# A change to a kernel

A Trainium2 kernel in raw Bass. Each change is traced through the code before it is run; then its result is given, and at the end why.

## The inputs

From the reference program:

~~~python
D_MODEL = 2048
BATCH = 1
SEQ = 256
DEPTH = 2
D_CONV = 512
D_HGRN = 768
D_RET = 768
D_MIX = D_CONV + D_HGRN + D_RET
CONV_WIDTH = 31
HGRN_HEAD_DIM = 128
HGRN_HEADS = D_HGRN // HGRN_HEAD_DIM
RET_HEAD_DIM = 128
RET_HEADS = D_RET // RET_HEAD_DIM
CHUNK = 64
D_FF = 4 * D_MODEL
ROPE_BASE = 10000.0
LN_EPS = 1e-5
DEEPNORM_ALPHA = (2.0 * DEPTH) ** 0.25
DEEPNORM_BETA = (8.0 * DEPTH) ** -0.25
SPLITS = (D_CONV, D_CONV,
          D_HGRN, D_HGRN, D_HGRN, D_HGRN,
          D_RET, D_RET, D_RET, D_RET)
D_IN = sum(SPLITS)
HEAD_DIM = 128
GRID_W = 64
NA_HEADS = 6
NA_WIN_H = 8
NA_WIN_W = 16
DN_HEADS = 6
DN_CONV = 5
DN_CHUNK = 64
MEM_HEADS = 4
MEM_LEN = 256
DIFF_HEADS = 6
DIFF_VDIM = 2 * HEAD_DIM
Q_BLOCK = 128
ROPE_THETA = 10000.0
EPS = 1e-6
N_EVEN = (DEPTH + 1) // 2
N_ODD = DEPTH // 2
NA_W = NA_HEADS * HEAD_DIM
DN_W = DN_HEADS * HEAD_DIM
MEM_W = MEM_HEADS * HEAD_DIM
DIFF_W = DIFF_HEADS * DIFF_VDIM
MIX_W = NA_W + DN_W + MEM_W
def setup_inputs(seed=0):
    out = dict(first_inputs(seed))
    for name, value in second_inputs(seed + 1).items():
        if name != "x":
            out[name + "_2"] = value
    return out
def setup_inputs(seed=0):
    import zlib
    import numpy as np
    out = dict(_drawn_inputs(seed))
    spreads = {}
    factors = {'b_dw': 5.812,
     'conv_ln_g': 8.0,
     'conv_ln_b': 8.0,
     'hgrn_lb': 8.0,
     'hgrn_norm_g': 8.0,
     'ret_gn_g': 8.0,
     'ret_gn_b': 8.0,
     'mem_norm_g_2': 8.0,
     'na_q_norm_2': 8.0,
     'na_k_norm_2': 8.0,
     'na_rpb_2': 8.0,
     'dn_dt_bias_2': 8.0,
     'dn_out_norm_2': 3.271,
     'e_mem_q_norm_2': 8.0,
     'e_mem_k_norm_2': 8.0,
     'df_q_norm_2': 7.211,
     'df_k_norm_2': 8.0,
     'df_subln_2': 12.714,
     'o_mem_q_norm_2': 8.0,
     'o_mem_k_norm_2': 8.0}
    for name, (base, spread) in spreads.items():
        noise = np.random.default_rng([zlib.crc32(name.encode()), seed]).standard_normal(out[name].shape)
        drawn = base * np.exp(spread * noise) if base else spread * noise
        out[name] = __import__('jax').numpy.asarray(drawn.astype(out[name].dtype))
    for name, factor in factors.items():
        out[name] = (out[name] * factor).astype(out[name].dtype)
    return out
~~~

## The kernel

This version passes the check below. Parts that the changes do not touch are left out, as marked.

~~~python
import math
import numpy as np
import concourse.bass as bass
from concourse import mybir
F32 = mybir.dt.float32
F32R = mybir.dt.float32r
I32 = mybir.dt.int32
ACT = mybir.ActivationFunctionType
ALU = mybir.AluOpType
AX_X = mybir.AxisListType.X
P = 128
SEQ = 256
TT = SEQ // P
D = 2048
KT = D // P
NC = 512
# ... lines 17 to 28 left out
BLOCKS = 8
KB = KT // BLOCKS
AHEAD = 6
class Count:
# ... lines 33 to 41 left out
    def next(self, who, n=1):
        self.seen[who] = self.seen.get(who, self.first) + n
        return self.sem, self.seen[who]
# ... lines 45 to 79 left out
def set_up(nc, dram, out):
# ... lines 81 to 83 left out
    def sb(name, address, shape, dtype=F32):
        size = 4 * int(np.prod(shape[1:]))
        return nc.alloc_sbuf_tensor_at("sb_" + name, shape, dtype, offset=base + address)
# ... lines 87 to 91 left out
    k.sb, k.sb_small = sb, small
    K = 1024
# ... lines 94 to 100 left out
    k.scratch = 80 * K
    k.p0 = 112 * K
# ... lines 103 to 110 stand in the diff
    k.small, k.small_end = t0 + 2 * K, t0 + 4 * K
    k.stats = small("stats", [P, TT, D // NC, 6])
# ... lines 113 to 127 left out
    k.ps_unit = nc.alloc_psum_tensor("ps_unit", [P, 2, TT, NC], F32)
    k.ps = nc.alloc_psum_tensor("ps_mix", [P, 4, NC], F32)
    def count(*names):
        return (Count(nc.alloc_semaphore(name)) for name in names)
# ... lines 132 to 136 left out
    k.raw_ready = [nc.alloc_semaphore(f"raw_ready{j}") for j in range(BLOCKS)]
    k.hi_ready = nc.alloc_semaphore("hi_ready")
    k.lo_ready = nc.alloc_semaphore("lo_ready")
# ... lines 140 to 147 stand in the diff
    k.stats_units = 0
    k.consts_in, k.row_in, k.eps_set, k.turn_source = count("consts_in", "row_in", "eps_set", "turn_source")
    k.x_in = [Count(nc.alloc_semaphore(f"x_in{c}")) for c in range(D // NC)]
# ... lines 151 to 155 left out
def sp_units(sp, k, weights, units, column=0):
    first = k.block0["sp"]
    k.block0["sp"] += units * BLOCKS
    with sp.Fori(0, units // 2) as i:
        for s in range(2):
            sp_unit(sp, k, weights, 0, i * (2 * BLOCKS) + first, s, i * (2 * NC) + (column + s * NC))
def sp_first_units(sp, k, x, weights):
    w = weights.rearrange("(kt p) n -> p kt n", p=P)
    for c in range(CONV_UNITS * BLOCKS):
        j, at = c % BLOCKS, c // BLOCKS * NC
        if c % 2 == 0 and c // 2 < D // NC:
            cols = slice(c // 2 * NC, (c // 2 + 1) * NC)
# ... lines 168 to 177 left out
        kt = KB * j
# ... lines 179 to 186 left out
def act_split(act, k, b0, c):
    j = c % BLOCKS
    act.wait_ge(k.raw_ready[j], b0 * 2 + 16 * (c // BLOCKS + 1))
    k.nc.scalar.activation(k.w_hi[:, j], k.raw[:, j], ACT.Copy).then_inc(k.hi_ready, 1)
def dve_split(dve, k, b0, c):
    j = c % BLOCKS
    dve.wait_ge(k.hi_ready, b0 + (c + 1))
    k.nc.vector.tensor_tensor(k.w_lo[:, j], k.raw[:, j], k.w_hi[:, j].bitcast(F32), ALU.subtract).then_inc(k.lo_ready, 1)
def pe_block(pe, k, b0, c, hi, lo, tiles=range(TT)):
    s, j = c // BLOCKS % 2, c % BLOCKS
    if 0 in tiles:
        if j == 0:
            pe.wait_ge(k.evacuated, b0 + (c + BLOCKS))
        pe.wait_ge(k.lo_ready, b0 + (c + 1))
    for n in range(KB):
        kt = KB * j + n
        for t in tiles:
            tokens = slice(t * P, (t + 1) * P)
            acc = k.ps_unit[:, s, t, :]
# ... lines 206 to 214 left out
def seam_bank(k, n):
    t, c = SEAM_BANKS[n]
    part = slice(4 * c, 4 * c + 4), slice(t * P, (t + 1) * P)
    return k.ps[:, n % 4, :].rearrange("p (a s) -> p a s", a=4), k.a_hi[:, part[0], part[1]], k.a_lo[:, part[0], part[1]]
def pe_seam_bank(pe, k, tile, n):
    t, c = SEAM_BANKS[n]
    pe.wait_ge(*k.turn_source.next("pe"))
    if n >= 4:
        pe.wait_ge(*k.turn_lo.next("pe bank"))
    for x in range(4):
        last = k.nc.tensor.transpose(k.ps[:, n % 4, x * P:(x + 1) * P], tile(4 * c + x, t), k.ident)
# ... lines 226 to 231 left out
        last = pe_block(pe, k, b0, c0 + j, hi, lo, (0,))
# ... lines 233 to 238 left out
def pe_seam_first(pe, k, b0, tile):
# ... lines 240 to 253 left out
    k.turn_lo.next("pe bank", 4)
def act_seam_bank(act, k, n):
    bank, hi, _ = seam_bank(k, n)
    act.wait_ge(*k.turned.next("act"))
    k.nc.scalar.activation(hi, bank, ACT.Copy).then_inc(*k.turn_hi.up())
# ... lines 259 to 269 left out
def dve_seam_bank(dve, k, n):
    bank, hi, lo = seam_bank(k, n)
    dve.wait_ge(*k.turn_hi.next("dve"))
    k.nc.vector.tensor_tensor(lo, bank, hi.bitcast(F32), ALU.subtract).then_inc(*k.turn_lo.up())
def dve_seam(dve, k, b0, u, chunk, norm):
    c0 = (u + 1) * BLOCKS
    def statistics(t):
        cols = slice(chunk * NC, (chunk + 1) * NC)
# ... lines 278 to 282 left out
        ins = add_residual(k, x, k.ps_unit[:, u % 2, t], norm.scale)
# ... lines 284 to 286 left out
        else:
            ins.then_inc(k.evacuated, BLOCKS)
            dve.wait_ge(k.evacuated, b0 + (u + 3) * BLOCKS)
# ... lines 290 to 312 left out
class LayerNorm:
# ... lines 314 to 317 left out
    def columns(self, dve, k, tile, chunks):
# ... lines 319 to 323 left out
        parts = [(t, slice(c * NC, (c + 1) * NC)) for c in chunks for t in tiles]
        for t, cols in parts:
            last = v.scalar_tensor_tensor(k.x[:, t, cols], k.x[:, t, cols], k.mv[:, t, 0:1], k.gain[:, cols],
                                          ALU.subtract, ALU.mult)
# ... lines 328 to 335 left out
class RootMeanSquare:
# ... lines 337 to 343 left out
    def columns(self, dve, k, tile, chunks):
# ... lines 345 to 352 left out
        for c in chunks:
            cols = slice(c * NC, (c + 1) * NC)
# ... lines 355 to 376 left out
def pe_even_out(pe, k, mixed, tile):
# ... lines 378 to 380 left out
    for c in range((OUT_UNITS - 1) * BLOCKS):
        for g in {0: (0, 1, 2), 1: (3,), 2: (4,), 4: (5,), 5: (6, 7)}.get(c, ()):
            if g < EVEN_EARLY:
                if g >= 2:
                    pe.wait_ge(*k.turn_lo.next("pe bank"))
# ... lines 386 to 402 left out
def act_out_units(act, k, root):
    first = k.block0["act"]
    k.block0["act"] += OUT_UNITS * BLOCKS
    for c in range(AHEAD, OUT_UNITS * BLOCKS + SEAM - 1):
        act_split(act, k, first, c)
    act_seam(act, k, first, OUT_UNITS * BLOCKS, root)
def dve_out_units(dve, k, norm):
# ... lines 410 to 412 left out
    for u in range(OUT_UNITS - 1):
        for c in range(AHEAD, AHEAD + BLOCKS):
            if c == AHEAD + BLOCKS - 1:
                residual(dve, k, first, u, u, norm.scale)
            dve_split(dve, k, first, u * BLOCKS + c)
    last = OUT_UNITS - 1
    for c in range(AHEAD, BLOCKS + SEAM - 1):
        dve_split(dve, k, first, last * BLOCKS + c)
    dve_seam(dve, k, first, last, last, norm)
def pe_first_units(pe, k, tile):
# ... lines 423 to 430 left out
    k.turn_lo.next("pe bank", 4)
def pe_units(pe, k, units, tile=None):
# ... lines 433 to 443 left out
    if pairs:
        with pe.Fori(0, pairs) as i:
            for c in range(2 * BLOCKS):
                pe_block(pe, k, i * (2 * BLOCKS) + first, c, k.a_hi, k.a_lo)
def split_units(eng, k, who, split, units, take=None, last=False):
    first = k.block0[who]
    k.block0[who] += units * BLOCKS
    pairs = units // 2
    def pair(b0, i, ending):
        for s in range(2):
            for c in range(AHEAD, AHEAD + BLOCKS):
                if take and c == AHEAD + BLOCKS - 1:
# ... lines 456 to 459 left out
    if loops:
        with eng.Fori(0, loops) as i:
# ... lines 462 to 466 left out
class Meanwhile:
    def __init__(self, eng, k, who, block, units, take=None):
        self.eng, self.k, self.block, self.take = eng, k, block, take
        self.ahead = 0 if who == "pe" else AHEAD
        self.first = k.block0[who]
        k.block0[who] += units * BLOCKS
        self.done, self.blocks = 0, units * BLOCKS
# ... lines 474 to 491 left out
    def evacuated(self, units):
        return self.k.evacuated, 2 * BLOCKS + self.first + units * BLOCKS
def wait_unit(eng, k, b0, s):
    eng.wait_ge(k.block_done, b0 + (s + 2) * BLOCKS)
def act_take_proj(act, k, column=0):
    def take(b0, s, i):
        wait_unit(act, k, b0, s)
        k.nc.scalar.activation(k.proj[:, :, bass.ds(i * (2 * NC) + (column + s * NC), NC)], k.ps_unit[:, s],
                               ACT.Copy).then_inc(k.evacuated, BLOCKS)
# ... lines 501 to 509 left out
def residual(dve, k, b0, u, chunk, scale=None):
    wait_unit(dve, k, b0, u)
    cols = bass.ds(chunk * NC, NC)
    add_residual(k, k.x[:, :, cols], k.ps_unit[:, u % 2], scale).then_inc(k.evacuated, BLOCKS)
    dve.wait_ge(k.evacuated, b0 + (u + 3) * BLOCKS)
    for t in range(TT):
        last = k.nc.vector.bn_stats(k.stats[:, t, bass.ds(chunk, 1), :].rearrange("p c s -> p (c s)"), k.x[:, t, cols])
    last.then_inc(k.stats_ready, 1)
def pe_turn_bank(pe, k, tile, g, bank=None):
    if bank is None:
        pe.wait_ge(*k.turn_source.next("pe"))
        if g >= 4:
            pe.wait_ge(*k.turn_lo.next("pe bank"))
        bank = k.ps[:, g % 4, :]
    bank = bank.rearrange("p (a s) -> p a s", a=KB)
    for n in range(KB):
        for t in range(TT):
            last = k.nc.tensor.transpose(bank[:, n, t * P:(t + 1) * P], tile(KB * g + n, t), k.ident)
# ... lines 528 to 531 left out
def pe_turn_step(pe, k, tile, j):
# ... lines 533 to 535 left out
    if j == BLOCKS - 1:
        k.turn_lo.next("pe bank", 4)
def pe_turn_end(pe, k):
    pe.wait_ge(*k.turn_lo.next("pe", BLOCKS))
    k.turn_lo.next("pe bank", 4)
def act_turn_bank(act, k, g, bank=None):
    act.wait_ge(*k.turned.next("act"))
    bank = k.ps[:, g % 4, :] if bank is None else bank
    k.nc.scalar.activation(k.a_hi[:, KB * g:KB * (g + 1), :],
                           bank.rearrange("p (a s) -> p a s", a=KB), ACT.Copy).then_inc(*k.turn_hi.up())
# ... lines 546 to 548 left out
def dve_turn_bank(dve, k, g, bank=None):
    dve.wait_ge(*k.turn_hi.next("dve"))
    part = slice(KB * g, KB * (g + 1))
    bank = k.ps[:, g % 4, :] if bank is None else bank
    k.nc.vector.tensor_tensor(k.a_lo[:, part, :], bank.rearrange("p (a s) -> p a s", a=KB),
                              k.a_hi[:, part, :].bitcast(F32), ALU.subtract).then_inc(*k.turn_lo.up())
# ... lines 555 to 568 left out
def dve_layer_norm(dve, k, units, done, run=no_blocks, after=no_step):
# ... lines 570 to 573 left out
        last = v.bn_aggr(k.mv[:, t, :], k.stats[:, t].rearrange("p c s -> p (c s)"))
# ... lines 575 to 580 left out
    for c in range(D // NC):
        cols = slice(c * NC, (c + 1) * NC)
        for t in range(TT):
            last = v.scalar_tensor_tensor(k.x[:, t, cols], k.x[:, t, cols], k.mv[:, t, 0:1], k.gain[:, cols],
                                          ALU.subtract, ALU.mult)
# ... lines 586 to 600 left out
def act_scale_residual(act, k, j):
    t, c = divmod(j, D // NC)
    part = k.x[:, t, c * NC:(c + 1) * NC]
    ins = k.nc.scalar.activation(part, part, ACT.Copy, scale=ALPHA)
    if j == BLOCKS - 1:
# ... lines 606 to 611 stand in the diff
    w2_groups = w2.rearrange("(q kt p) n -> p q kt n", kt=KT, p=P)
    w1_rows = w1.rearrange("(kt p) n -> p kt n", p=P)
    with sp.Fori(0, FF_GROUPS) as q:
        b0 = q * (FF_UNITS * BLOCKS) + first
# ... lines 616 to 621 stand in the diff
                    src = w2_groups[:, bass.ds(q, 1), rows, (u - 4) * NC:(u - 3) * NC].rearrange("p q kt n -> p (q kt) n")
                sp.wait_ge(k.block_done, b0 + (u * BLOCKS + j + 1))
                sp.dma_start(k.raw[:, j], src).then_inc(k.raw_ready[j], 16)
def pe_feed_forward(pe, k, layer, tile, between=None, after=None):
# ... lines 626 to 640 stand in the diff
        for u in range(FF_UNITS):
            hi, lo = (k.a_hi, k.a_lo) if u < 4 else (k.f_hi, k.f_lo)
# ... lines 643 to 645 left out
            if after and g0 == FF_GROUPS - 1 and u == FF_UNITS - 1:
                pe_seam_last(pe, k, b0, u, hi, lo, after)
                continue
# ... lines 649 to 656 stand in the diff
                    between(u, j)
                pe_block(pe, k, b0, u * BLOCKS + j, hi, lo)
# ... lines 659 to 666 stand in the diff
    done = layer * FF_GROUPS * 4
    def group(q, between=None, root=None):
        b0 = q * (FF_UNITS * BLOCKS) + first
        n = q * 4 + done
        for u in range(FF_UNITS):
            for j in range(AHEAD, AHEAD + 4):
# ... lines 673 to 682 stand in the diff
                continue
            for j in range(AHEAD + 4, AHEAD + 8):
# ... lines 685 to 694 stand in the diff
    group(0, scale)
# ... lines 696 to 713 stand in the diff
    done = layer * FF_GROUPS * 4
    scaled = k.x_scaled.next("dve")
    if norm:
        k.stats_units += FF_GROUPS * OUT_UNITS
    def group(q, between=None, norm=None):
        b0 = q * (FF_UNITS * BLOCKS) + first
        n = q * 4 + done
        for u in range(FF_UNITS):
            for j in range(AHEAD, AHEAD + 4):
                dve_split(dve, k, b0, u * BLOCKS + j)
# ... lines 724 to 733 stand in the diff
                continue
            for j in range(AHEAD + 4, AHEAD + 8):
                if u >= 4 and j == AHEAD + 7:
                    if u == 4:
                        dve.wait_ge(*scaled)
                    residual(dve, k, b0, u, u - 4)
# ... lines 740 to 745 stand in the diff
CA, CG = 0, CONV_C
HQ, HF, HI, HG = (2 * CONV_C + n * HW for n in range(4))
# ... lines 748 to 759 left out
def first_buffers(k):
    K = 1024
# ... lines 762 to 784 left out
    k.mem_gain = k.sb("mem_gain", k.p0 + 48 * K, [P, D])
# ... lines 786 to 814 left out
def in_halves(buffer):
    return buffer[:].rearrange("p (x n) -> p x n", x=2)
def tile_of(halves, n):
    x, n = divmod(n, HEADS)
    return halves[:, x, n * P:(n + 1) * P]
def head_of(halves, h):
    x, h = divmod(h, HEADS // 2)
# ... lines 822 to 824 left out
def dve_positions(dve, k):
# ... lines 826 to 832 left out
        last = v.tensor_scalar(k.cos[:, t, :], k.inv_freq[:], k.pos_f[:, t:t + 1], None, ALU.mult)
# ... lines 834 to 837 left out
    step(v.tensor_scalar(k.turns[:], k.turns[:], near, None, ALU.subtract))
    first, second = 6.28125, 2029 / 2.0 ** 20
    for part in (first, second, 2 * math.pi - first - second):
# ... lines 841 to 867 left out
def act_conv(act, k, l, run):
    a = k.nc.scalar
    act.wait_ge(*run.evacuated(0))
# ... lines 871 to 881 left out
def pe_conv(pe, k, l, run):
    run(4)
    pe.wait_ge(*k.conv_rows_in.next("pe", 32))
    for c in range(4):
        last = k.nc.tensor.transpose(k.ps[:, 0, c * 32:(c + 1) * 32], k.conv_rows[:, c * P:(c + 1) * P],
                                     k.ident[0:CONV_W + 1, 0:CONV_W + 1])
    last.then_inc(*k.conv_weights.up())
    pe.wait_ge(*k.conv_gated.next("pe"))
    for c in range(4):
        for t in range(TT):
            last = k.nc.tensor.transpose(k.ps[:, 1 + c // 2, (c % 2) * SEQ + t * P:(c % 2) * SEQ + (t + 1) * P],
                                         k.proj[:, t, CA + c * P:CA + (c + 1) * P], k.ident)
# ... lines 894 to 900 left out
    for t in range(TT):
        for c in range(4):
            last = k.nc.tensor.transpose(k.ps[:, 1 + t, c * P:(c + 1) * P], k.conv_y[:, c, t * P:(t + 1) * P], k.ident)
    last.then_inc(*k.conv_back.up())
def dve_conv(dve, k, l, run):
# ... lines 906 to 917 left out
    sem, done = k.conv_tap.now()
# ... lines 919 to 935 left out
        last = v.bn_aggr(k.conv_mv[:, t, :], k.conv_stats[:, t, :])
# ... lines 937 to 939 left out
    for t in range(TT):
        v.scalar_tensor_tensor(k.proj[:, t, CA:CA + CONV_C], k.ps[:, 1 + t, :], k.conv_mv[:, t, 0:1], k.conv_gain[:],
                               ALU.subtract, ALU.mult).then_inc(*k.dve_step.up())
# ... lines 943 to 948 left out
        last = v.scalar_tensor_tensor(y, y, k.conv_rstd[:, t:t + 1], k.conv_shift[:], ALU.mult, ALU.add)
    last.then_inc(*k.conv_linear.up())
def hgrn_turn(k, at):
    for h in range(HEADS):
        for t in range(TT):
            last = k.nc.tensor.transpose(k.ps[:, h // 2, (h % 2) * SEQ + t * P:(h % 2) * SEQ + (t + 1) * P],
                                         k.proj[:, t, at + h * P:at + (h + 1) * P], k.ident)
    return last
def pe_hgrn_gates(pe, k, l, run):
# ... lines 958 to 963 left out
    pe.wait_ge(*run.evacuated(3))
    hgrn_turn(k, HF).then_inc(*k.h_fT.up())
def pe_hgrn(pe, k, l, run):
# ... lines 967 to 989 left out
    pe.wait_ge(*run.evacuated(5))
# ... lines 991 to 1027 left out
def act_hgrn(act, k, l, run):
    a = k.nc.scalar
    act.wait_ge(*run.evacuated(2))
# ... lines 1031 to 1038 left out
    act.wait_ge(*run.evacuated(6))
# ... lines 1040 to 1071 left out
def dve_hgrn_gates(dve, k, l, tap):
# ... lines 1073 to 1078 left out
    if tap == 22:
# ... lines 1080 to 1082 left out
        if l:
            dve.wait_ge(*k.h_lbT.next("dve"))
            step(v.tensor_copy(k.h_lb[:], k.ps[:, 3, 0:HEADS * DEPTH].rearrange("p (h n) -> p h n", h=HEADS)))
            v.tensor_tensor(delta, k.h_lb[:, :, 1], k.h_lb[:, :, 0], ALU.subtract).then_inc(*k.h_lb_log.up())
# ... lines 1087 to 1090 left out
    elif tap == 27:
        v.scalar_tensor_tensor(k.h_k, k.h_k, -1.0, in_halves(k.h_d1), ALU.mult, ALU.subtract).then_inc(*k.h_kx.up())
# ... lines 1093 to 1169 left out
        last = v.tensor_tensor(yt, yt, k.h_ms[:, t * HEADS:(t + 1) * HEADS].unsqueeze(2).to_broadcast([P, HEADS, HD]),
                               ALU.mult)
# ... lines 1172 to 1193 left out
        last = g.tensor_tensor(x2, x2, w1, ALU.add)
        step(last)
def pool_retention(pool, k, l):
# ... lines 1197 to 1199 left out
    pool.wait_ge(k.evacuated, 2 * BLOCKS + k.block0["pool"] + RV // NC * BLOCKS)
    pool_rotate(pool, k, RQ)
    pool.sem_inc(*k.r_roped.up())
    pool_rotate(pool, k, RK)
    pool.sem_inc(*k.r_key_roped.up())
# ... lines 1205 to 1208 left out
def pe_retention(pe, k, l, run):
    tensor = k.nc.tensor
    def turn(at, bank):
        for p in range(HEADS // 2):
            for x in range(2):
                for t in range(TT):
                    last = tensor.transpose(k.ps[:, (bank + p) % 4, x * SEQ + t * P:x * SEQ + (t + 1) * P],
                                            pairs_at(k.proj, at)(p)[:, t, x * HD:(x + 1) * HD], k.ident)
        return last
# ... lines 1218 to 1220 left out
    turn(RQ, 0).then_inc(*k.r_qT.up())
# ... lines 1222 to 1224 left out
    turn(RK, 3).then_inc(*k.r_kT.up())
# ... lines 1226 to 1238 left out
    pe.wait_ge(*run.evacuated((RG - HQ + NC - 1) // NC))
# ... lines 1240 to 1250 left out
def act_retention(act, k, l, run):
# ... lines 1252 to 1267 left out
    act.wait_ge(*run.evacuated(run.blocks // BLOCKS))
    a.activation(rg, rg, ACT.Silu).then_inc(*k.r_gate.up())
def dve_retention(dve, k, l, run):
# ... lines 1271 to 1288 left out
        last = v.bn_stats(k.r_stats[:, n, :], o[:, n, :])
    step(last)
    for n in range(TT * HEADS):
        last = v.bn_aggr(k.r_mv[:, n, :], k.r_stats[:, n, :])
# ... lines 1293 to 1303 left out
    dve.sem_inc(*k.turn_source.up(BLOCKS - HEADS // 2))
# ... lines 1305 to 1323 left out
DIRS = 2 * HEADS
# ... lines 1325 to 1335 left out
    K = 1024
# ... lines 1337 to 1461 left out
        last = k.nc.scalar.activation(junk[:, t, :], src[:, t, :], ACT.Square, accum_out=k.ss[:, t, 0:1])
# ... lines 1463 to 1471 left out
        last = v.bn_aggr(k.mv[:, t, :], k.stats[:, t].rearrange("p c s -> p (c s)"))
# ... lines 1473 to 1543 left out
    for kt in range(KT):
        k.nc.tensor.matmul(out, k.gw_hi[:, kt, :], k.a_hi[:, kt, :], start=kt == 0, stop=False)
        k.nc.tensor.matmul(out, k.gw_lo[:, kt, :], k.a_hi[:, kt, :], start=False, stop=False)
        last = k.nc.tensor.matmul(out, k.gw_hi[:, kt, :], k.a_lo[:, kt, :], start=False, stop=kt == KT - 1)
# ... lines 1548 to 1551 left out
        last = k.nc.tensor.transpose(k.ps[:, t, 0:DN_GATES], k.gate_rows[:, t * P:(t + 1) * P],
                                     k.ident[0:DN_GATES, 0:DN_GATES])
    last.then_inc(*k.gates_done.up())
def act_gate_split(act, k):
    act.wait_ge(*k.gw_in.next("act", 16))
    k.nc.scalar.activation(k.gw_hi[:], k.gw_raw[:], ACT.Copy).then_inc(*k.gw_hi_ready.up())
# ... lines 1558 to 1567 left out
def act_take_columns(act, k, columns):
    def take(b0, s, i):
        wait_unit(act, k, b0, s)
        at = columns[2 * i + s]
        k.nc.scalar.activation(k.proj[:, :, at:at + NC], k.ps_unit[:, s], ACT.Copy).then_inc(k.evacuated, BLOCKS)
    return take
def act_take_memory(act, k):
    def take(b0, s, i):
        wait_unit(act, k, b0, s)
        k.nc.scalar.activation(k.kv[:, :, bass.ds(i * (2 * NC) + s * NC, NC)], k.ps_unit[:, s],
                               ACT.Copy).then_inc(k.evacuated, BLOCKS)
    return take
def pe_attention(pe, k, maps, arrays, run=no_blocks, apart=0):
    tensor = k.nc.tensor
    _, att_e, att_t = arrays
    def turn(n):
        pe.wait_ge(*k.at_e.next("pe"))
        if n >= 1:
            pe.wait_ge(*k.at_c.next("pe free"))
        for t in range(TT):
            for kt in range(TT):
                last = tensor.transpose(k.ps[:, 2, kt * SEQ + t * P:kt * SEQ + (t + 1) * P],
                                        att_e[:, n % 2, t, kt * P:(kt + 1) * P], k.ident)
        last.then_inc(*k.at_t.up())
# ... lines 1592 to 1671 left out
    last = bias[:, :, :, GRID - 1:]
    return bass.AP(last.tensor, last.offset, [list(step) for step in last.ap[:-1]] + [[-1, GRID]])
# ... lines 1674 to 1723 left out
    part = k.head_ss[:, :, first:first + n]
    k.nc.scalar.activation(part, part, ACT.Sqrt, scale=1.0 / HD, bias=k.eps[:, 1:2]).then_inc(*k.heads_rooted.up())
def dve_divide(dve, k, first, n):
    dve.wait_ge(*k.heads_rooted.next("dve"))
    part = k.head_ss[:, :, first:first + n]
# ... lines 1729 to 1734 left out
def act_even_inputs(act, k, run):
# ... lines 1736 to 1739 left out
    act.wait_ge(*run.evacuated(0))
# ... lines 1741 to 1752 left out
    def keep(group, to):
        act.wait_ge(*k.dn_turned.next("act"))
        a.activation(to, k.ps[:, group % 4, :].rearrange("p (a s) -> p a s", a=2), ACT.Copy).then_inc(*k.dn_turn_kept.up())
    for part in range(3):
# ... lines 1757 to 1762 left out
        if part == 1:
            act.wait_ge(*run.evacuated(2))
# ... lines 1765 to 1776 left out
        last = a.activation(k.dn_sq[:, t, :], k.proj[:, t, DQ:DQ + 2 * HW], ACT.Square)
# ... lines 1778 to 1782 left out
    act.wait_ge(*run.evacuated(5))
# ... lines 1784 to 1788 left out
    act.wait_ge(*run.evacuated(7))
# ... lines 1790 to 1793 left out
def pe_even_inputs(pe, k, run):
# ... lines 1795 to 1801 left out
        last = tensor.transpose(k.ps[:, 3, c * DN_TAPS:(c + 1) * DN_TAPS], k.dn_rows[:, c * P:(c + 1) * P],
                                k.ident[0:DN_TAPS, 0:DN_TAPS])
    last.then_inc(*k.dn_wT.up())
    pe.wait_ge(*run.evacuated(0))
    run(1)
    groups = 0
    def turn(tile):
        nonlocal groups
        if groups >= 4:
            pe.wait_ge(*k.dn_turn_kept.next("pe"))
        for x in range(2):
            for y in range(2):
                last = tensor.transpose(k.ps[:, groups % 4, x * SEQ + y * P:x * SEQ + (y + 1) * P], tile(x, y), k.ident)
        last.then_inc(*k.dn_turned.up())
        groups += 1
    for part in range(3):
# ... lines 1818 to 1839 left out
    tensor.transpose(k.ps[:, 0, 0:4], k.gain_rows[:], k.ident[0:4, 0:4]).then_inc(*k.att_gainT.up())
    run.rest()
def dve_even_inputs(dve, k, run):
# ... lines 1843 to 1856 left out
    v.tensor_tensor(k.dn_beta[:], k.dn_x[:, :, 0:DIRS], k.dn_sp[:, :, 0:DIRS], ALU.subtract).then_inc(*k.dn_lnb.up())
# ... lines 1858 to 1865 left out
    sem, done = k.dn_tap.now()
    for part in range(3):
# ... lines 1868 to 1881 left out
        if part == 0:
            dve.wait_ge(*k.dn_cums.next("dve"))
            sums = k.ps[:, 3, 0:4 * DIRS].rearrange("p (t x n) -> p t x n", t=TT, x=2)
            v.tensor_copy(k.dn_cum[:], sums[:, :, 0, :])
            step(v.tensor_copy(k.dn_total[:], sums[:, :, 1, :]))
            v.tensor_tensor(k.dn_tail[:], k.dn_total[:], k.dn_cum[:], ALU.subtract).then_inc(*k.dn_cum_kept.up())
# ... lines 1888 to 1893 left out
        last = v.tensor_reduce(k.head_ss[:, t, 0:DIRS], k.dn_sq[:, t, :].rearrange("p (n e) -> p n e", n=DIRS), AX_X, ALU.add)
# ... lines 1895 to 1900 left out
        last = scale_heads(k, k.proj, DQ, DIRS, 0, t)
# ... lines 1902 to 1906 left out
        last = v.tensor_scalar(k.att_gain[:, n:n + 1], k.att_gain[:, n:n + 1], k.att_gain[:, n + 1:n + 2], HD ** -0.5,
                               ALU.mult, ALU.mult)
# ... lines 1909 to 1914 left out
        last = scale_heads(k, k.proj, MQ, MEM_HEADS, E_MQ, t)
# ... lines 1916 to 1941 left out
def pe_even_attention(pe, k):
    pe.wait_ge(*k.att_scaled.next("pe"))
    for n, (_, src, h, gain) in enumerate(even_pairs(k)):
        if n == 4:
            pe.wait_ge(k.evacuated, 2 * BLOCKS + k.block0["pe"])
# ... lines 1947 to 2010 left out
        last = g.tensor_tensor(gate, gate, k.dn_norm[:].unsqueeze(1).to_broadcast([P, HEADS, HD]), ALU.mult)
# ... lines 2012 to 2024 left out
def act_delta(act, k, run):
    a = k.nc.scalar
    for g in range(HEADS):
        act.wait_ge(*k.dn_qkT.next("act"))
        at = 2 * g % HEADS
        a.activation(k.dn_t[:, 2 * g // HEADS, at:at + 2, :], unit_banks(k)[:, g % 4, :].rearrange("p (a s) -> p a s", a=2),
                     ACT.Copy).then_inc(*k.dn_qkT_kept.up())
    for t in range(TT):
        act.wait_ge(*k.dn_rel.next("act"))
        a.activation(k.dn_dec[t][:], k.dn_dec[t][:], ACT.Exp).then_inc(*k.dn_decay.up())
        a.activation(k.dn_rows_t[:, t], k.ident.unsqueeze(1).to_broadcast([P, DIRS, P]), ACT.Copy).then_inc(*k.dn_unit.up())
    banks = 0
    inverse = (k.dn_inv, k.dn_inv2)
    for n, t in LEVEL_ORDER:
        if n < LEVELS - 1:
            for g in range(3):
                act.wait_ge(*k.dn_m_done.next("act"))
                a.activation(k.dn_m[:, 4 * g:4 * g + 4, :], bank_of(k, banks), ACT.Copy).then_inc(*k.dn_m_kept.up())
                banks += 1
            banks += 3
        if n > 0 and not turned_by_blocks(n):
            for g in range(3):
                act.wait_ge(*k.dn_it_done.next("act"))
                a.activation(inverse[t][:, 4 * g:4 * g + 4, :], bank_of(k, banks), ACT.Copy).then_inc(*k.dn_it_kept.up())
                banks += 1
    for d in range(2):
        act.wait_ge(*k.dn_s_done.next("act"))
        a.activation(k.dn_state[:, dirs(d), :], direction(unit_banks(k), d), ACT.Copy).then_inc(*k.dn_s_kept.up())
# ... lines 2053 to 2107 left out
    def group(count, kept, g, left, right, turn=False):
# ... lines 2109 to 2214 left out
        part = slice(4 * g, 4 * g + 4)
# ... lines 2216 to 2326 left out
        last = own.tensor_tensor(x2, x2, w1, ALU.add)
# ... lines 2328 to 2338 left out
def act_keep_turned(act, k, run, pairs, n):
    for p in range(n):
        act.wait_ge(*k.o_turned.next("act"))
        bank = (k.o_turn_kept.made - k.o_turn_kept.first) % 4
# ... lines 2343 to 2345 left out
def act_odd_attention(act, k, run):
    a = k.nc.scalar
    run(2)
    act.wait_ge(*run.evacuated(0))
# ... lines 2350 to 2361 left out
    act.wait_ge(*run.evacuated(3))
# ... lines 2363 to 2367 left out
    act.wait_ge(*run.evacuated(6))
# ... lines 2369 to 2403 left out
    act.wait_ge(*run.evacuated(12))
# ... lines 2405 to 2407 left out
def pe_turn_pairs(pe, k, run, pairs, n):
    for p in range(n):
# ... lines 2410 to 2412 left out
        for x in range(2):
            for t in range(TT):
                last = k.nc.tensor.transpose(k.ps[:, g % 4, x * SEQ + t * P:x * SEQ + (t + 1) * P],
                                             pairs(p)[:, t, x * HD:(x + 1) * HD], k.ident)
        last.then_inc(*k.o_turned.up())
        run(p % 2)
def pe_odd_attention(pe, k, run):
# ... lines 2420 to 2435 left out
    for n in range(HEADS + 2):
# ... lines 2437 to 2445 left out
        if 1 <= n <= HEADS:
# ... lines 2447 to 2449 left out
            for t in range(TT):
                for kt in range(TT):
                    last = tensor.transpose(k.ps[:, 2, kt * SEQ + t * P:kt * SEQ + (t + 1) * P],
                                            k.att_e[:, (n - 1) % 2, t, kt * P:(kt + 1) * P], k.ident)
            last.then_inc(*k.d_t.up())
        if n >= 2:
            h = n - 2
            if h == 0:
                pe.wait_ge(*run.evacuated(9))
# ... lines 2459 to 2469 left out
def dve_odd_attention(dve, k, run):
# ... lines 2471 to 2479 left out
        for n, (x, part) in enumerate(((0, 0), (1, 1), (1, 0), (0, 1))):
# ... lines 2481 to 2491 left out
        last = scale_heads(k, k.proj, MQ, MEM_HEADS, SS_MQ, t)
# ... lines 2493 to 2495 left out
        last = v.tensor_tensor(mem_q, mem_q, k.o_mem_gain[:].unsqueeze(1).to_broadcast([P, MEM_HEADS, HD]), ALU.mult)
    last.then_inc(*k.o_queries.up())
    dve.wait_ge(*k.o_lam_exp.next("dve"))
    step(v.tensor_tensor(k.lam[:, 2:3], k.lam[:, 0:1], k.lam[:, 1:2], ALU.subtract))
# ... lines 2500 to 2516 left out
    for n in range(HEADS + 2):
        run(2)
        if 1 <= n <= HEADS:
# ... lines 2520 to 2527 left out
            for t in range(TT):
                last = v.scalar_tensor_tensor(e0[:, t, :], e0[:, t, :], k.att_sum[:, m, t:t + 1], e1[:, t, :],
                                              ALU.mult, ALU.subtract)
# ... lines 2531 to 2546 left out
    for h in range(HEADS):
        if h % 2 == 0:
            dve.wait_ge(*k.o_gate_done.next("dve"))
        cols = slice(h * 2 * HD, (h + 1) * 2 * HD)
# ... lines 2551 to 2563 left out
FIRST_SUMS = DEPTH * (OUT_UNITS + FF_GROUPS * OUT_UNITS)
# ... lines 2565 to 2567 left out
def rows_tile(buffer):
    return lambda kt, t: buffer[:, t, kt * P:(kt + 1) * P]
def tokens(ap):
    return ap.rearrange("(t p) d -> p t d", p=P)
def two_blocks_kernel(nc, dram, out):
# ... lines 2573 to 2576 left out
    with nc.Block() as block:
        @block.sync
        def _(sp):
# ... lines 2580 to 2598 left out
            for c in range(OUT_UNITS):
                sp.wait_ge(k.stats_ready, FIRST_SUMS + OUT_UNITS + c + 1)
                cols = slice(c * NC, (c + 1) * NC)
                sp.dma_start(tokens(k.out[0])[:, :, cols], k.x[:, :, cols]).then_inc(*k.stored.up(16))
# ... lines 2603 to 2609 stand in the diff
                pool.dma_start(k.pos_i[:], d["positions"].rearrange("a (t p) -> p (a t)", p=P)).then_inc(*k.pos_in.up(16))
            pool.dma_start(k.inv_freq[:], d["c_inv_freq"][0].partition_broadcast(P)).then_inc(*k.pos_in.up(16))
            for l in range(DEPTH):
# ... lines 2613 to 2620 left out
                pool_rows(pool, k, d["ln2_g"][l], d["ln2_b"][l])
                if l == DEPTH - 1:
# ... lines 2623 to 2629 stand in the diff
                gates = d["e_w_in_2"][0].rearrange("(kt p) n -> p kt n", p=P)[:, :, W_GATES:W_GATES + DN_GATES]
                pool.dma_start(k.gw_raw[:], gates).then_inc(*k.gw_in.up(16))
# ... lines 2632 to 2640 left out
        def _(act):
            for c in range(AHEAD):
                act_split(act, k, 0, c)
                act_turn_bank(act, k, c)
            for g in range(AHEAD, BLOCKS):
# ... lines 2646 to 2682 left out
        def _(dve):
            dve.sem_inc(k.evacuated, 2 * BLOCKS)
            dve.sem_inc(k.f_lo_ready, 2)
            dve.wait_ge(*k.consts_in.next("dve", 16))
            for g in range(BLOCKS):
                if g % 2 == 0:
                    dve.wait_ge(*k.x_in[g // 2].next("dve", 16))
                    dve.sem_inc(*k.turn_source.up(2))
                if g < AHEAD:
# ... lines 2692 to 2708 left out
            dve_layer_norm(dve, k, FF_GROUPS * OUT_UNITS, k.normed, run)
# ... lines 2710 to 2725 left out
            dve_turn(dve, k)
            split_units(dve, k, "dve", dve_split, OUT_UNITS, dve_take_residual(dve, k), last=True)
# ... lines 2728 to 2734 stand in the diff
                    pe_first_units(pe, k, x_tile(k))
                else:
# ... lines 2737 to 2777 left out
~~~

## The check

Each version is built for the chip and then run in the instruction-level simulator with its race detector on. The run must end, and the outputs must be finite and agree with the reference within bounds. A version can fail by a data race, a semaphore race, a deadlock, NaN or inf, wrong values, a read of memory that it has not written, or a refusal by the build. The simulator fills memory that was never written with NaN and refuses most reads of bytes that still belong to an earlier tile.

## Change 1, to the kernel above

~~~diff
--- before.py
+++ after.py
@@ -103,8 +103,8 @@
     k.proj = sb("proj", k.p0, [P, TT, D_IN])
     k.f_hi = sb("f_hi", k.p0, [P, KT, SEQ], F32R)
     k.f_lo = sb("f_lo", k.p0 + 16 * K, [P, KT, SEQ], F32R)
-    k.relu = sb("relu", k.p0 + 32 * K, [P, 2, TT, NC])
-    k.relu2 = sb("relu2", k.p0 + 40 * K, [P, 2, TT, NC])
+    k.f_out = sb("f_out", k.p0 + 32 * K, [P, 2, TT * NC])
+    k.f_in = sb("f_in", k.p0 + 40 * K, [P, 2, TT * NC])
     t0 = 168 * K
     k.square = sb("square", t0, [P, 4, P])
     k.ident, k.tri, k.tri_t, k.ones = (k.square[:, n, :] for n in range(4))
@@ -140,8 +140,9 @@
     k.block_done = nc.alloc_semaphore("block_done")
     k.evacuated = nc.alloc_semaphore("evacuated")
     k.block0 = dict.fromkeys(("sp", "act", "dve", "pe", "pool"), 0)
+    k.f_moved_sp, k.f_moved_act, k.f_moved_pool = ([nc.alloc_semaphore(f"f_moved_{who}{u}") for u in range(2)]
+                                                   for who in ("sp", "act", "pool"))
     k.relu2_ready = nc.alloc_semaphore("relu2_ready")
-    k.f_turned = nc.alloc_semaphore("f_turned")
     k.f_lo_ready = nc.alloc_semaphore("f_lo_ready")
     k.f_hi_ready = nc.alloc_semaphore("f_hi_ready")
     k.stats_ready = nc.alloc_semaphore("stats_ready")
@@ -606,6 +607,16 @@
         ins.then_inc(*k.x_scaled.up())
 FF_GROUPS = D_FF // D
 FF_UNITS = 2 * (D // NC)
+SQ = 32
+SP_SQUARES, ACT_SQUARES, SQUARES = 4, 10, 16
+def moved_square(k, u, n):
+    a, b = divmod(n, 4)
+    part = TT * NC // 4
+    return k.f_in[b * SQ:(b + 1) * SQ, u % 2, a * part:(a + 1) * part],         k.f_out[a * SQ:(a + 1) * SQ, u % 2, b * part:(b + 1) * part]
+def feature_rows(k, u, t):
+    return k.f_out[:, u % 2, :].rearrange("p (a t m j) -> p t m a j", a=4, t=TT, m=4)[:, t]
+def feature_tokens(buffer, u, t):
+    return buffer[:, 4 * u:4 * u + 4, t * P:(t + 1) * P].rearrange("p m (a j) -> p m a j", a=4)
 def sp_feed_forward(sp, k, w1, w2):
     first = k.block0["sp"]
     k.block0["sp"] += FF_GROUPS * FF_UNITS * BLOCKS
@@ -616,6 +627,10 @@
         for u in range(FF_UNITS):
             for j in range(BLOCKS):
                 rows = slice(KB * j, KB * (j + 1))
+                if 2 <= u <= 5 and j == 0:
+                    sp.wait_ge(k.evacuated, b0 + (u + 1) * BLOCKS)
+                    for n in range(0, SP_SQUARES):
+                        sp.dma_start(*moved_square(k, u - 2, n)).then_inc(k.f_moved_sp[u % 2], 16)
                 if u < 4:
                     src = w1_rows[:, rows, bass.ds(q * D + u * NC, NC)]
                 else:
@@ -626,15 +641,6 @@
     first = k.block0["pe"]
     k.block0["pe"] += FF_GROUPS * FF_UNITS * BLOCKS
     done = layer * FF_GROUPS * 4
-    def turn(n, u):
-        pe.wait_ge(k.relu2_ready, n + (u + 3))
-        pe.wait_ge(k.f_lo_ready, n + (u + 1))
-        for kt in range(4):
-            bank = k.ps[:, 2 * (u % 2) + kt // 2, :].rearrange("p (a s) -> p a s", a=2)
-            for t in range(TT):
-                last = k.nc.tensor.transpose(bank[:, kt % 2, t * P:(t + 1) * P],
-                                             k.relu2[:, u % 2, t, kt * P:(kt + 1) * P], k.ident)
-        last.then_inc(k.f_turned, 1)
     def group(q, g0, between=None):
         b0 = q * (FF_UNITS * BLOCKS) + (first + g0 * FF_UNITS * BLOCKS)
         n = q * 4 + (done + g0 * 4)
@@ -649,8 +655,6 @@
             for j in range(BLOCKS):
                 if u == 4 and j == 0:
                     pe.wait_ge(k.f_lo_ready, n + 5)
-                if j == 4 and 1 <= u <= 4:
-                    turn(n, u - 1)
                 if u == 4 and j == 6:
                     pe.wait_ge(k.f_lo_ready, n + 6)
                 if between:
@@ -659,8 +663,6 @@
     group(0, 0)
     for q in range(1, FF_GROUPS):
         group(0, q, between if q == FF_GROUPS - 1 else None)
-def turned_unit(k, u):
-    return k.ps[:, 2 * (u % 2):2 * (u % 2) + 2, :].rearrange("p b (a s) -> p (b a) s", a=2)
 def act_feed_forward(act, k, layer, between=None, root=None):
     first = k.block0["act"]
     k.block0["act"] += FF_GROUPS * FF_UNITS * BLOCKS
@@ -673,10 +675,6 @@
                 act_split(act, k, b0, u * BLOCKS + j)
                 if between:
                     between(u, j - AHEAD)
-            if 1 <= u <= 4:
-                act.wait_ge(k.f_turned, n + (u + 2))
-                k.nc.scalar.activation(k.f_hi[:, 4 * (u - 1):4 * u, :], turned_unit(k, u - 1),
-                                       ACT.Copy).then_inc(k.f_hi_ready, 1)
             if root and u == FF_UNITS - 1:
                 act_split(act, k, b0, u * BLOCKS + AHEAD + 4)
                 act_seam(act, k, b0, FF_UNITS * BLOCKS, root)
@@ -685,10 +683,15 @@
                 act_split(act, k, b0, u * BLOCKS + j)
                 if between:
                     between(u, j - AHEAD)
+                if 1 <= u <= 4 and j == AHEAD + 4:
+                    act.wait_ge(k.relu2_ready, n + u)
+                    for t in range(TT):
+                        last = k.nc.scalar.activation(feature_tokens(k.f_hi, u - 1, t), feature_rows(k, u - 1, t), ACT.Copy)
+                    last.then_inc(k.f_hi_ready, 1)
             if u < 4:
-                wait_unit(act, k, b0, u)
-                act.wait_ge(k.relu2_ready, n + (u + 1))
-                k.nc.scalar.activation(k.relu[:, u % 2], k.ps_unit[:, u % 2], ACT.Relu).then_inc(k.evacuated, BLOCKS)
+                act.wait_ge(k.evacuated, b0 + (u + 3) * BLOCKS)
+                for piece in range(SP_SQUARES, ACT_SQUARES):
+                    act.dma_start(*moved_square(k, u, piece)).then_inc(k.f_moved_act[u % 2], 16)
     def scale(u, j):
         if u == 1:
             act_scale_residual(act, k, j)
@@ -696,18 +699,15 @@
     with act.Fori(1, FF_GROUPS - 1) as q:
         group(q)
     group(FF_GROUPS - 1, between, root)
-def pool_feed_forward(pool, k, layer):
+def pool_feed_forward(pool, k):
     first = k.block0["pool"]
     k.block0["pool"] += FF_GROUPS * FF_UNITS * BLOCKS
-    done = layer * FF_GROUPS * 4
-    with pool.Fori(0, FF_GROUPS) as q:
+    for q in range(FF_GROUPS):
         b0 = q * (FF_UNITS * BLOCKS) + first
-        n = q * 4 + done
         for u in range(4):
             pool.wait_ge(k.evacuated, b0 + (u + 3) * BLOCKS)
-            pool.wait_ge(k.f_turned, n + (u + 1))
-            k.nc.gpsimd.tensor_tensor(k.relu2[:, u % 2], k.relu[:, u % 2], k.relu[:, u % 2],
-                                      ALU.mult).then_inc(k.relu2_ready, 1)
+            for n in range(ACT_SQUARES, SQUARES):
+                pool.dma_start(*moved_square(k, u, n)).then_inc(k.f_moved_pool[u % 2], 16)
 def dve_feed_forward(dve, k, layer, between=None, norm=None):
     first = k.block0["dve"]
     k.block0["dve"] += FF_GROUPS * FF_UNITS * BLOCKS
@@ -724,10 +724,12 @@
                 if between:
                     between(u, j - AHEAD)
             if 1 <= u <= 4:
-                dve.wait_ge(k.f_hi_ready, n + u)
-                part = slice(4 * (u - 1), 4 * u)
-                k.nc.vector.tensor_tensor(k.f_lo[:, part, :], turned_unit(k, u - 1), k.f_hi[:, part, :].bitcast(F32),
-                                          ALU.subtract).then_inc(k.f_lo_ready, 1)
+                dve.wait_ge(k.f_moved_sp[(u - 1) % 2], q * (32 * SP_SQUARES) + (2 * layer * FF_GROUPS + (u + 1) // 2) * 16 * SP_SQUARES)
+                dve.wait_ge(k.f_moved_act[(u - 1) % 2], q * (32 * (ACT_SQUARES - SP_SQUARES)) + (2 * layer * FF_GROUPS + (u + 1) // 2) * 16 * (ACT_SQUARES - SP_SQUARES))
+                dve.wait_ge(k.f_moved_pool[(u - 1) % 2], q * (32 * (SQUARES - ACT_SQUARES)) + (2 * layer * FF_GROUPS + (u + 1) // 2) * 16 * (SQUARES - ACT_SQUARES))
+                sums = k.f_in[:, (u - 1) % 2, :]
+                k.nc.vector.scalar_tensor_tensor(k.f_out[:, (u - 1) % 2, :], sums, 0.0, sums, ALU.max, ALU.mult)\
+                    .then_inc(k.relu2_ready, 1)
             if norm and u == FF_UNITS - 1:
                 dve_split(dve, k, b0, u * BLOCKS + AHEAD + 4)
                 dve_seam(dve, k, b0, u, u - 4, norm)
@@ -740,6 +742,20 @@
                 dve_split(dve, k, b0, u * BLOCKS + j)
                 if between:
                     between(u, j - AHEAD)
+                if 1 <= u <= 4 and j == AHEAD + 4:
+                    dve.wait_ge(k.f_hi_ready, n + u)
+                    for t in range(TT):
+                        last = k.nc.vector.tensor_tensor(feature_tokens(k.f_lo, u - 1, t), feature_rows(k, u - 1, t),
+                                                         feature_tokens(k.f_hi, u - 1, t).bitcast(F32), ALU.subtract)
+                    last.then_inc(k.f_lo_ready, 1)
+            if u < 4:
+                wait_unit(dve, k, b0, u)
+                dve.wait_ge(k.f_lo_ready, n + (u + 1))
+                for t in range(TT):
+                    out = k.f_out[:, u % 2, :].rearrange("p (b t m j) -> p t b m j", b=4, t=TT, m=4)[:, t]
+                    sums = k.ps_unit[:, u % 2, t, :].rearrange("p (m b j) -> p b m j", m=4, b=4)
+                    last = k.nc.vector.transpose(out, sums)
+                last.then_inc(k.evacuated, BLOCKS)
     with dve.Fori(0, FF_GROUPS - 1) as q:
         group(q)
     group(FF_GROUPS - 1, between, norm)
@@ -2603,7 +2619,6 @@
             sp.wait_ge(*k.stored.now())
         @block.gpsimd
         def _(pool):
-            pool.sem_inc(k.relu2_ready, 2)
             nc.gpsimd.memset(k.eps[:, 0:1], LN_EPS)
             nc.gpsimd.memset(k.eps[:, 1:2], EPS).then_inc(*k.eps_set.up())
             with nc.allow_non_contiguous_dma(reason="positions"):
@@ -2623,7 +2638,7 @@
                     pool.dma_start(k.mem[:], tokens(d["mem_2"][0])).then_inc(*k.mem_in.up(16))
                     pool.dma_start(k.mem_gain[:], d["mem_norm_g_2"].partition_broadcast(P)).then_inc(*k.mem_in.up(16))
                 k.block0["pool"] += (IN_UNITS + OUT_UNITS) * BLOCKS
-                pool_feed_forward(pool, k, l)
+                pool_feed_forward(pool, k)
             pool.wait_ge(*k.normed.next("pool", BLOCKS))
             pool_rows(pool, k, d["e_ln_g_2"][0])
             with nc.allow_non_contiguous_dma(reason="24 columns"):
@@ -2728,7 +2743,6 @@
         @block.tensor
         def _(pe):
             pe.sem_inc(k.block_done, BLOCKS)
-            pe.sem_inc(k.f_turned, 2)
             pe.wait_ge(*k.consts_in.next("pe", 16))
             for l in range(DEPTH):
                 if l == 0:
~~~

### Trace

1. The diff, in order.
   - Buffers: `k.relu` and `k.relu2` become `f_out` (p0+32K) and `f_in` (p0+40K), each `[P, 2, 1024]`.
   - Semaphores: three pairs of `f_moved_*` are added and `f_turned` goes.
   - Helpers: `moved_square`, `feature_rows`, `feature_tokens`.
   - SP: four moves per unit at `2 <= u <= 5, j == 0`.
   - PE: `turn` and its waits go.
   - ACT: the f_hi copy reads `f_out`; the Relu evacuation becomes six DMA starts.
   - Pool: the squares become six DMA starts per unit, in a Python loop.
   - DVE: a fused relu-square, f_lo from `f_out`, and 32x32 transposes of `ps_unit` that raise `evacuated`.
   - Initial `sem_inc`s of `relu2_ready` and `f_turned` go.

2. Space. Old: 2·2·512·4 = 8 KiB per buffer. New: 2·1024·4 = 8 KiB at the same addresses. The end is p0+48K, where `mem_gain` starts, so the footprint is unchanged.

3. Does the layout come out right? Let token = t·128+a·32+i and feature = m·128+b·32+j. `sums` is read in order (b, m, j), so each run of 32 is one (b, m) square. Transposing within the 32-partition group puts the value at partition a·32+j, column b·256+t·128+m·32+i of `f_out`. `moved_square` with n=6 gives a=1, b=2: source partitions 32:64, columns 512:768; destination partitions 64:96, columns 256:512. So `f_in[b·32+j, a·256+t·128+m·32+i]` holds it, and partition b·32+j is the feature inside chunk m. `feature_rows` unpacks (a t m j) to p, m, a, j, and `feature_tokens` places it at `[p, 4u+m, t·128+a·32+j]`. This is exactly the transposed matrix that f_hi needs. The 16 values of n cover all of `f_in`: SP 0..3, ACT 4..9, Pool 10..15.

4. Is the arithmetic the same? `scalar_tensor_tensor(out, sums, 0.0, sums, ALU.max, ALU.mult)` gives max(x,0)·x, which is x² for positive x and a zero otherwise. The argument order matches `v.scalar_tensor_tensor(k.x..., k.x..., k.mv..., k.gain..., ...)`. Values agree with relu squared.

5. Are the operands legal? The transpose reads one PSUM tensor in fp32 and writes SBUF. The Trainium skill's VectorE page gives its transpose as independent 32×32 blocks, which is the use made here. Its free patterns are (4,4,32), at most three dims. The f_lo subtraction has two SBUF inputs, both starting at partition 0, with three free dims each. The move DMAs are SBUF to SBUF, with the partition in dim 0. The skill does not state a dtype limit for the VectorE transpose; this stays a small doubt.

6. Do the `f_moved` thresholds match? SP, layer 0, q=0: u=1 gives 0+(1)·64=64 on index 0; u=2 gives 64 on index 1; u=3 gives 128 on index 0; u=4 gives 128 on index 1. Each index receives 4·16=64 per use, two uses per group, so q adds 128 = 32·4. Middle, q=2, u=3: 256+128=384 = six uses. Layer 1 adds 2·4·64=512 = eight uses. ACT and Pool have the same form with 96. Only full totals are awaited.

7. Can increments of the next use meet an earlier wait? Moves of unit v+2 start after `evacuated` for v+2. DVE raises that after its own wait on unit v's `f_moved` and after `f_lo_ready`. The increments are therefore ordered behind the wait, which meets the warning of the skill's DMA page about in-flight DMAs sharing a semaphore.

8. `relu2_ready` without its initial 2: ACT waits n+u for unit u-1. At q=0, u=1 this is 1, raised by the first DVE square; at u=4 it is 4. Last group: n+4=16. `f_lo_ready` keeps its initial 2: unit u waits n+u+1, so unit 2 needs 3, meaning unit 0 finished; unit 0 of q=1 needs 5, meaning unit 2 of q=0 finished. These close reuse of `f_out[u % 2]`.

9. Can an access overlap another in `f_out` or `f_in`? The transpose writes, then `evacuated` releases the moves. DVE overwrites `f_out` only after all three `f_moved` waits. ACT reads after `relu2_ready`; DVE reads `f_out` for f_lo after `f_hi_ready`, which also makes its own square visible. The next transpose waits for that f_lo. A new move into `f_in` waits for that transpose, hence for the old square. No gap remains.

10. PSUM. Transposes come after `wait_unit`, so PE is working in the other half of `ps_unit`. PE's next entry waits `evacuated >= b0+c+8`; for u=2 that is 24 = 16 initial + unit 0. Only `last` increments, but VectorE is strict FIFO by the skill. The removed `turn` used `k.ps`; seam banks after the group follow earlier a_lo turns, whose `turn_lo` PE has already awaited.

11. f_hi and f_lo against PE: PE at u=4 waits `n + 5` before j=0, meaning units 0..2 (kt 0..11), and `n + 6` before j=6, meaning unit 3 (kt 12..15). With KB=2, j=6 starts at kt 12. In the next group f_hi is written only after unit 0's `block_done`, behind PE's previous reads.

12. Does the order deadlock? At loop u, DVE splits blocks 8u+6..8u+9, squares unit u-1, splits 8u+10, makes f_lo, splits on to 8u+13, then transposes unit u. SP moves unit v before loading block 8(v+2); by then it has loaded 8v+15, while DVE's evacuation of v needs only through 8v+13. SP's load of 8v+15 needs block 8v+7 done, already split. ACT moves unit u after its splits through 8u+13; DVE needs no more from it before evacuating u. At u=4 f_lo follows the split of block 42, loaded once block 34 (j=2) is done, and PE stops only at j=6. Pool waits only for evacuations. No cycle closes.

13. First write into the aliased region: the transpose of unit 0 follows PE's `block_done` of the FF unit, which depends on the mixed output having been consumed, the same gate that the former ACT write had. Whether left-out lines still name `k.relu` or how many semaphores exist is not printed; six more against one removed is small.

14. Weighing: no certain or possible fault was met. The riskiest new access is the DVE square overwriting `f_out` while moves read it, closed by the three `f_moved` waits at full totals. The forecast is that the version passes, with residual doubt on the fp32 transpose with multi-dimensional patterns.

Verdict before the run: it passes the check (chance of passing: 80 in 100).

### Result

The version passed the check. It also gave the right result on a Trainium2 chip.

## Why change 1 passed

A near version deadlocked:

~~~text
DeadlockException: Deadlock detected!
simulate(): machine quiescent with 50 timeline(s) still parked — deadlock:
  core 0 I-13413: parked on SemWait { wait: SyncWait { sync_type: semaphore, id: 109, ant_name: Some("lo_ready"), wait_mode: sem_ge_imm, wait_value: Some(164), wait_reg: None }, receive_overhead_ns: 29 }
  core 0 I-134
~~~

From that version to this one:

~~~diff
--- before.py
+++ after.py
@@ -691,6 +691,6 @@
             if u < 4:
                 act.wait_ge(k.evacuated, b0 + (u + 3) * BLOCKS)
-                for n in range(SP_SQUARES, ACT_SQUARES):
-                    act.dma_start(*moved_square(k, u, n)).then_inc(k.f_moved_act[u % 2], 16)
+                for piece in range(SP_SQUARES, ACT_SQUARES):
+                    act.dma_start(*moved_square(k, u, piece)).then_inc(k.f_moved_act[u % 2], 16)
     def scale(u, j):
         if u == 1:
~~~

The fragile place is ACT's use of `n` in the feed-forward `group`. There `n = q * 4 + done` feeds `act.wait_ge(k.relu2_ready, n + u)`, and the same Python function now holds a loop over DMA pieces. This version names it `for piece in range(SP_SQUARES, ACT_SQUARES)`, so `n` stays the unit base: in the first group the wait at u=1 is for 1, which DVE's first square supplies.

The near version wrote `for n in range(SP_SQUARES, ACT_SQUARES)`. After u=0 that leaves n at 9, so u=1 waits for 10. DVE has raised `relu2_ready` once and then stops at `dve.wait_ge(k.f_hi_ready, n + u)`, which only ACT can satisfy.

The message fits. Both engines stop after splitting block 16+2=18 of the group (u=1, `j == AHEAD + 4`), so PE lacks block 19 and waits for `lo_ready` at b0+20. With 14 input and 4 output units before it, b0 is 144, giving the printed 164. The message names only that parked wait; the ACT and DVE pair is derived from the code, and 164 agrees with it.

The rule is Python's, from the code: a loop variable rebinds the name for the rest of the function. The other hand-offs hold as the trace's steps 6 to 12 count them.

The trace in hindsight. The forecast was right. Step 8 decided it: "At q=0, u=1 this is 1" is the true target, and step 12 ordered the engines around it. Neither step says why `n` is still the unit base after u=0, though a piece loop now stands in the same function; the near version broke exactly there, so this risk was closed by value but not examined.

Step 13 and the seam part of step 10 rested on left-out lines. The result settles the doubts about the fp32 transpose with multi-dimensional patterns, leftover uses of `k.relu`, and the number of semaphores: the build accepted all of them, and the chip run gave the right result.

To carry over. When a change adds a Python loop inside a function that builds semaphore targets, check that its loop variable does not rebind a name, such as `n`, used in a later wait of the same function.
